# A change to a kernel

A Trainium2 kernel in raw Bass. Each change is traced through the code before it is run; then its result is given, and at the end why.

## The inputs

From the reference program:

~~~python
D_MODEL = 1024
BATCH = 1
SEQ = 512
DEPTH = 1
CHUNK = 64
Q_BLOCK = 128
D_CONV = D_MODEL // 2
CONV_WIDTH = 31
N_DIFF_HEADS = 4
DIFF_HEAD_DIM = 64
VALUE_HEAD_DIM = 2 * DIFF_HEAD_DIM
D_ATTN = N_DIFF_HEADS * VALUE_HEAD_DIM
D_IN = 2 * D_CONV + 3 * D_ATTN
REL_BUCKETS = 32
REL_MAX_DIST = 128
N_EXPERTS = 32
TOP_K = 4
D_FF = D_MODEL
SWIGLU_LIMIT = 7.0
SWIGLU_ALPHA = 1.702
MOE_BLOCK = 128
EPS = 1e-5
kernel_name = "hybrid_conv_diffattn_moe_block"
_drawn_inputs = setup_inputs
def setup_inputs(seed: int = 0) -> dict:
    key = jax.random.key(seed)
    ks = jax.random.split(key, 21)
    f32 = jnp.float32
    def nrm(k, shape, scale):
        return jax.random.normal(k, shape, f32) * scale
    return {
        "x": nrm(ks[0], (BATCH, SEQ, D_MODEL), 1.0),
        "norm_mix_g": 1.0 + nrm(ks[1], (DEPTH, D_MODEL), 0.02),
        "w_in": nrm(ks[2], (DEPTH, D_MODEL, D_IN), D_MODEL ** -0.5),
        "conv_w": nrm(ks[3], (DEPTH, CONV_WIDTH, D_CONV), CONV_WIDTH ** -0.5),
        "conv_b": nrm(ks[4], (DEPTH, D_CONV), 0.01),
        "conv_ln_g": 1.0 + nrm(ks[5], (DEPTH, D_CONV), 0.02),
        "conv_ln_b": nrm(ks[6], (DEPTH, D_CONV), 0.01),
        "q_norm_g": 1.0 + nrm(ks[7], (DEPTH, 2, DIFF_HEAD_DIM), 0.02),
        "k_norm_g": 1.0 + nrm(ks[8], (DEPTH, 2, DIFF_HEAD_DIM), 0.02),
        "lambda_qk": nrm(ks[9], (DEPTH, 4, DIFF_HEAD_DIM), 0.1),
        "subln_g": 1.0 + nrm(ks[10], (DEPTH, VALUE_HEAD_DIM), 0.02),
        "rel_bias": nrm(ks[11], (REL_BUCKETS, N_DIFF_HEADS), 0.5),
        "w_out": nrm(ks[12], (DEPTH, D_CONV + D_ATTN, D_MODEL), (D_CONV + D_ATTN) ** -0.5),
        "norm_ffn_g": 1.0 + nrm(ks[13], (DEPTH, D_MODEL), 0.02),
        "router_w": nrm(ks[14], (DEPTH, D_MODEL, N_EXPERTS), D_MODEL ** -0.5),
        "router_b": nrm(ks[15], (DEPTH, N_EXPERTS), 0.01),
        "w_gate_up": nrm(ks[16], (DEPTH, N_EXPERTS, D_MODEL, 2 * D_FF), D_MODEL ** -0.5),
        "b_gate_up": nrm(ks[17], (DEPTH, N_EXPERTS, 2 * D_FF), 0.01),
        "w_down": nrm(ks[18], (DEPTH, N_EXPERTS, D_FF, D_MODEL), D_FF ** -0.5),
        "b_down": nrm(ks[19], (DEPTH, N_EXPERTS, D_MODEL), 0.01),
    }
def setup_inputs(seed=0):
    import zlib
    import numpy as np
    out = dict(_drawn_inputs(seed))
    spreads = {}
    factors = {'conv_b': 3.393, 'conv_ln_b': 3.882, 'router_b': 3.047, 'b_gate_up': 8.0, 'b_down': 8.0}
    for name, (base, spread) in spreads.items():
        noise = np.random.default_rng([zlib.crc32(name.encode()), seed]).standard_normal(out[name].shape)
        drawn = base * np.exp(spread * noise) if base else spread * noise
        out[name] = __import__('jax').numpy.asarray(drawn.astype(out[name].dtype))
    for name, factor in factors.items():
        out[name] = (out[name] * factor).astype(out[name].dtype)
    return out
~~~

## The kernel

This version passes the check below. Parts that the changes do not touch are left out, as marked.

~~~python
import math
from contextlib import ExitStack
import concourse.bass as bass
from concourse import mybir
F32 = mybir.dt.float32
F32R = mybir.dt.float32r
I32 = mybir.dt.int32
U32 = mybir.dt.uint32
ALU = mybir.AluOpType
ACT = mybir.ActivationFunctionType
AX = mybir.AxisListType
P = 128
S, D = 512, 1024
T, KT = S // P, D // P
# ... lines 15 to 17 left out
BUCKETS, CHUNK = 32, 64
E, TOPK, FF = 32, 4, 1024
# ... lines 20 to 24 left out
EXTRA = S * TOPK // P
ITEMS = E + EXTRA
PLACES = ITEMS + 4
NOWHERE = 1 << 20
REL = S + P
CW = 2048
RING, FRONT_RING, HI = 12, 6, 3
N_FRONT = 14
AHEAD = 3
PER_ITEM = 12
UP, DOWN = 8, 4
PE_TAPS = CW // P
def bucket_onehot():
    import numpy as np
    half = BUCKETS // 2
# ... lines 40 to 52 left out
def build(nc, x, norm_mix_g, w_in, conv_w, conv_b, conv_ln_g, conv_ln_b, q_norm_g, k_norm_g,
# ... lines 54 to 56 left out
    with ctx:
        base = (nc.sbuf_base + 63) // 64 * 64
        def at(name, shape, dt, offset):
            return nc.alloc_sbuf_tensor_at(name, shape, dt, offset=base + offset)
        def sem(name):
            return ctx.enter_context(nc.semaphore(name))
        ring = at("ring", [P, RING, CW], F32, 0)
        wlo = at("wlo", [P, RING, CW], F32R, 0)
        whi = at("whi", [P, HI, CW], F32R, RING * CW * 4)
        c0 = (RING + HI) * CW * 4
        diag = at("diag", [P, PE_TAPS, P], F32, 5 * CW * 4)
        ident = at("ident", [P, P], F32, c0)
        ident_r = at("ident_r", [P, P], F32R, c0 + 512)
# ... lines 70 to 75 stand in the diff
        rb = at("rb", [P, E], F32, c0 + 5120)
        iota_e = at("iota_e", [P, E], F32, c0 + 5248)
        row_e = at("row_e", [P, E], F32, c0 + 5376)
        cw_sb = at("cw_sb", [P, 4, TAPS], F32, c0 + 5504)
        vecs = at("vecs", [P, 40], F32, c0 + 6016)
        thr = vecs[:, 28:29]
# ... lines 82 to 90 left out
        item_e = at("item_e", [P, PLACES], F32, c0 + 6368)
        item_e_i = at("item_e_i", [1, PLACES], I32, c0 + 6592)
        item_row_i = at("item_row_i", [1, PLACES], I32, c0 + 6816)
        last_item_i = at("last_item_i", [1, 2], I32, c0 + 7040)
        slots = at("slots", [P, 5, 2], I32, c0 + 7072)
        slots_moved = at("slots_moved", [P, 4, 2], I32, c0 + 5504)
        r0 = c0 + 7168
# ... lines 98 to 129 left out
        qk_ss = at("qk_ss", [P, 2, 32], F32, c0 + 3072)
        qk_rstd = at("qk_rstd", [P, 2, 32], F32, c0 + 3328)
        att = at("att", [P, 2, 8], F32, c0 + 3584)
        inv_sum = at("inv_sum", [P, T * H], F32, c0 + 3648)
        hn = at("hn", [P, T, D], F32, r0 + 49152)
        hnT = at("hnT", [P, 2, KT * P], F32, r0 + 66048)
        g_ffn = at("g_ffn", [P, D], F32, r0 + 74240)
# ... lines 137 to 144 stand in the diff
        payload = at("payload", [P, T, TOPK, 2], I32, k0 + 3520)
        idx8 = at("idx8", [P, 8], U32, k0 + 3776)
        top8 = at("top8", [P, T, 8], F32, k0 + 3808)
        f96 = at("f96", [P, 24], F32, k0 + 3936)
# ... lines 149 to 158 stand in the diff
        aT_hi = at("aT_hi", [P, KT, P], F32R, r0 + 28672)
        aT_lo = at("aT_lo", [P, KT, P], F32R, r0 + 32768)
        gate = at("gate", [P, FF], F32, r0 + 36864)
# ... lines 162 to 168 left out
        gateT = at("gateT", [E, T, P], F32, r0 + 66048)
        psum = ctx.enter_context(nc.psum_tensor("psum", [P, 8 * 512], F32))
        def bank(i, n=1):
            return psum[:, i * 512:(i + n) * 512]
# ... lines 173 to 176 left out
        slot_loaded = [sem(f"slot_loaded{s}") for s in range(RING)]
# ... lines 178 to 188 left out
        hi_ready, lo_ready, chunk_used = sem("hi_ready"), sem("lo_ready"), sem("chunk_used")
# ... lines 190 to 205 left out
        out_done, h1_done, payload_made = sem("out_done"), sem("h1_done"), sem("payload_made")
        ss2_done, hn_ready, hnT_done, hnT_evac, logits_done = (
            sem("ss2_done"), sem("hn_ready"), sem("hnT_done"), sem("hnT_evac"), sem("logits_done"))
        top_ready, gate_exp, mask_ready, rank_done, pay_ready, rows_scattered = (
            sem("top_ready"), sem("gate_exp"), sem("mask_ready"), sem("rank_done"), sem("pay_ready"),
            sem("rows_scattered"))
        e96_ready, count_done, flag_ready, prefix_done, tables_ready, items_done, items_ready = (
            sem("e96_ready"), sem("count_done"), sem("flag_ready"), sem("prefix_done"), sem("tables_ready"),
            sem("items_done"), sem("items_ready"))
        bhl_hi, bhl_ready = sem("bhl_hi"), sem("bhl_ready")
        sel0_ready, slot0_done, slot0_ready = sem("sel0_ready"), sem("slot0_done"), sem("slot0_ready")
        first_slots = [sem(f"first_slots{n}") for n in range(4)]
        xg_cleared, next_slots, xg_loaded, move_step, gates_ready, y_scattered, y_free = (
            sem("xg_cleared"), sem("next_slots"), sem("xg_loaded"), sem("move_step"), sem("gates_ready"),
            sem("y_scattered"), sem("y_free"))
        xgT_done, xgT_hi, xgT_ready = sem("xgT_done"), sem("xgT_hi"), sem("xgT_ready")
# ... lines 222 to 224 left out
        aT_done, aT_hi_done, aT_ready, y_ready = (
            sem("aT_done"), sem("aT_hi_done"), sem("aT_ready"), sem("y_ready"))
        gd_ready, gdT_done, gdT_evac, bias_dn_done, bias_dn_added, bhl_pad = (
# ... lines 228 to 233 stand in the diff
        FIRST_PE_TAP = TAPS - PE_TAPS
        dve_taps = [(c, w) for w in range(TAPS) for c in (0, 1)]
        dve_taps += [(2, 0), (3, 0)] + [(c, w) for w in range(1, FIRST_PE_TAP) for c in (2, 3)]
        dve_taps += [(2, w) for w in range(FIRST_PE_TAP, TAPS)]
        DVE_TAPS = len(dve_taps)
        MEAN, CENTRE, SQUARE, VARIANCE, DEVIATION, NORM, SILU, SPLIT, FIRST_TILE = 6, 6, 6, 7, 7, 8, 8, 9, 10
# ... lines 240 to 246 stand in the diff
        def slot(number):
            return (number + FRONT_RING) % RING
        def loads(body, number):
            return (body + number // PER_ITEM + FRONT_USES[slot(number)] + 1) * 16
        def chunk(body, number):
            return body * PER_ITEM + number + N_FRONT
        def hi_of(number):
            return (number + N_FRONT) % HI
        FIRST_HI = HI
# ... lines 256 to 258 left out
        def _(sp):
            for t in range(T):
                sp.dma_start(h1[:, t, :], x[t * P:(t + 1) * P, :]).then_inc(x_loaded[t], 16)
            for c in range(N_FRONT):
# ... lines 263 to 268 left out
                if c >= FRONT_RING:
                    sp.wait_ge(chunk_used, max(b for b in range(c) if FRONT_SLOT[b] == FRONT_SLOT[c]) + 1)
# ... lines 271 to 279 left out
                sp.dma_start(ring[:, FRONT_SLOT[c], :].rearrange("p (k n) -> p k n", k=parts),
                             src.rearrange("(k p) n -> p k n", p=P)).then_inc(slot_loaded[FRONT_SLOT[c]], 16)
            def load_up(number, expert, k):
                sp.dma_start(ring[:, slot(number), :], w_gate_up[expert, k * P:(k + 1) * P, :]
                             ).then_inc(slot_loaded[slot(number)], 16)
            def load_down(number, expert, j):
                src = w_down[expert, j * 2 * P:(j + 1) * 2 * P, :].rearrange("(k p) n -> p k n", p=P)
                sp.dma_start(ring[:, slot(number), :].rearrange("p (k n) -> p k n", k=2),
                             src).then_inc(slot_loaded[slot(number)], 16)
            sp.wait_ge(pv_done, len(units))
            for m in range(2 * UP + DOWN):
                if m == PER_ITEM - 3:
                    sp.wait_ge(hn_stored, 16 * T)
                if m == PER_ITEM - 1:
                    sp.wait_ge(xg_loaded, 16)
                if m >= PER_ITEM:
                    sp.wait_ge(chunk_used, chunk(0, m) - PER_ITEM + 1)
                elif m >= FRONT_RING:
                    last = max(c for c in range(N_FRONT) if FRONT_SLOT[c] == slot(m))
                    sp.wait_ge(chunk_used, last + 1)
# ... lines 300 to 326 left out
        def _(pool):
# ... lines 328 to 377 left out
            pool.wait_ge(chunk_used, N_FRONT)
            nc.gpsimd.iota(slot_no[:, :], pattern=[[1, P]], base=1, channel_multiplier=0,
                           allow_small_or_imprecise_dtypes=True).then_inc(e96_ready, 1)
            pool.wait_ge(e96_ready, 1)
            nc.gpsimd.iota(token_no[:, :], pattern=[[P, T]], base=-NOWHERE, channel_multiplier=1,
                           allow_small_or_imprecise_dtypes=True).then_inc(e96_ready, 1)
            pool.wait_ge(e96_ready, 2)
            late = 2
            for b in range(3):
                for numbers, first, step in ((e96, 0, 1), (r96, P * (b + 1), S)):
                    nc.gpsimd.iota(numbers[b * E:(b + 1) * E, :], pattern=[[0, P]], base=first, channel_multiplier=step,
                                   allow_small_or_imprecise_dtypes=True).then_inc(e96_ready, 1)
                    late += 1
# ... lines 391 to 397 stand in the diff
                    pool.wait_ge(xgT_done, 2 * n)
                pool.sem_inc(pool_passed, 1)
                pool.indirect_dma_start(
                    out=xg[:, :], out_offset=None, in_=hn_rows,
                    in_offset=bass.IndirectOffsetOnAxis(ap=index, axis=0), bounds_check=last_token,
                    oob_is_err=False).then_inc(xg_loaded, 16)
            def scatter_rows(t):
                pool.wait_ge(pay_ready, t + 1)
                for j in range(TOPK):
                    pool.indirect_dma_start(
                        out=slot_table, out_offset=bass.IndirectOffsetOnAxis(ap=dest[:, t, j:j + 1], axis=0),
                        in_=payload[:, t, j, :], in_offset=None, bounds_check=E * S - 1,
# ... lines 410 to 422 stand in the diff
                pool.wait_ge(y_ready, n + 1)
                pool.sem_inc(pool_passed, 1)
                pool.indirect_dma_start(
                    out=out, out_offset=bass.IndirectOffsetOnAxis(ap=slots[:, place, 0:1], axis=0),
                    in_=y_sb[:, :], in_offset=None, bounds_check=last_token,
                    oob_is_err=False, compute_op=ALU.add).then_inc(y_scattered, 16)
                pool.wait_ge(y_scattered, (n + 1) * 16)
                pool.sem_inc(y_free, 1)
            def move_slots(b):
                steps = 4 * (b - 1)
                token, gate = slice(0, 1), slice(1, 2)
                COPY = nc.gpsimd.tensor_copy
                COPY(slots_moved[:, :, token], slots[:, 1:5, token]).then_inc(move_step, 1)
                COPY(slots_moved[:, :, gate].bitcast(F32), slots[:, 1:5, gate].bitcast(F32)).then_inc(move_step, 1)
                pool.wait_ge(move_step, steps + 2)
                pool.sem_inc(pool_passed, 1)
                COPY(slots[:, 0:4, token], slots_moved[:, :, token]).then_inc(move_step, 1)
                COPY(slots[:, 0:4, gate].bitcast(F32), slots_moved[:, :, gate].bitcast(F32)).then_inc(move_step, 1)
# ... lines 441 to 453 left out
            pool.wait_ge(items_ready, 1)
            last = pool.value_load(last_item_i[0:1, 0:1], min_val=E - 1, max_val=ITEMS - 1)
            with pool.Fori(1, last) as b:
# ... lines 457 to 463 stand in the diff
                pool.dma_start(slots[:, 4, :], slot_table[bass.ds(row_after, P), :]).then_inc(next_slots, 16)
            before_last = pool.value_load(last_item_i[0:1, 1:2], min_val=E - 2, max_val=ITEMS - 2)
# ... lines 466 to 470 left out
        def _(act):
# ... lines 472 to 484 left out
            def hi_front(c):
                act.wait_ge(slot_loaded[FRONT_SLOT[c]], 16 * FRONT_SLOT[:c + 1].count(FRONT_SLOT[c]))
                if c >= HI:
                    act.wait_ge(chunk_used, c - HI + 1)
                nc.scalar.activation(whi[:, c % HI, :], ring[:, FRONT_SLOT[c], :], ACT.Copy).then_inc(hi_ready, 1)
            hi_front(0)
            act.wait_ge(gmix_loaded, 16)
            for k in range(KT):
                act.wait_ge(xT_done, k + 1)
                nc.scalar.activation(uT_hi[:, k, :], bank(k), ACT.Copy, scale=gmix[:, k:k + 1]).then_inc(uhi_done, 1)
            hi_front(1)
            hi_front(2)
            nc.scalar.activation(ident_r[:, :], ident[:, :], ACT.Copy).then_inc(cast_step, 1)
            for h in range(H):
                act.wait_ge(brow_done, h + 1)
                nc.scalar.activation(rows_st[:, h, 0:512], bank(ROW_BANK[h]), ACT.Copy).then_inc(brow_evac, 1)
            nc.scalar.activation(rows_st[:, :, 512:REL], bank(5).rearrange("p (h c) -> p h c", h=H), ACT.Copy).then_inc(brow_evac, 1)
            hi_front(3)
            def diagonals():
                act.wait_ge(cw_ready, 1)
                act.wait_ge(chunk_used, 6)
# ... lines 506 to 509 left out
            act.wait_ge(chunk_used, 2)
# ... lines 511 to 515 left out
            act.wait_ge(chunk_used, 4)
# ... lines 517 to 579 left out
            def silu():
# ... lines 581 to 585 left out
                nc.scalar.activation(uT_hi[:, 0:4, :], ln_tmp[:, :, :], ACT.Copy).then_inc(conv_hi, 1)
# ... lines 587 to 589 left out
            for i in range(len(units)):
# ... lines 591 to 596 left out
                nc.scalar.activation(pdT[:, i % 2, 0:(qb + 1) * P], bank(4)[:, 0:(qb + 1) * P],
                                     ACT.Copy).then_inc(pdT_evac, 1)
# ... lines 599 to 610 left out
            for t in range(T):
                act.wait_ge(oT_done, t + 1)
                nc.scalar.activation(uT_hi[:, 4:8, t * P:(t + 1) * P], bank(t).rearrange("p (h c) -> p h c", h=H),
                                     ACT.Copy, scale=sg).then_inc(oT_hi, 1)
            def root(t):
                act.wait_ge(h1_done, t + 1)
                nc.scalar.activation(hn[:, t, :], h1[:, t, :], ACT.Square, accum_out=ss2[:, t:t + 1]).then_inc(act_step, 1)
                act.wait_ge(act_step, T + t + 1)
                nc.scalar.activation(rstd2[:, t:t + 1], ss2[:, t:t + 1], ACT.Sqrt, bias=eps, scale=1.0 / D).then_inc(ss2_done, 1)
            def turned(t):
# ... lines 621 to 623 left out
                nc.scalar.activation(hnT[:, t % 2, :], bank(0, 2), ACT.Copy).then_inc(hnT_evac, 1)
            def store(t):
                act.wait_ge(hn_ready, t + 1)
                act.dma_start(hn_rows[t * P:(t + 1) * P, :], hn[:, t, :]).then_inc(hn_stored, 16)
            def gates_exp(t):
# ... lines 629 to 634 stand in the diff
            store(0)
            root(2)
# ... lines 637 to 642 left out
            turned(3)
            store(2)
# ... lines 645 to 659 stand in the diff
                    nc.scalar.activation(xT_hi[:, half * 4:half * 4 + 4, :], bank(6 + half), ACT.Copy).then_inc(xgT_hi, 1)
            def sigmoid(n):
                act.wait_ge(gate_ready, n + 1)
                if not (isinstance(n, int) and n == 0):
                    act.wait_ge(act_ready, n)
                nc.scalar.activation(sig[:, :], gate[:, :], ACT.Silu, scale=ALPHA).then_inc(sig_ready, 1)
            def aT_out(n):
                for half in range(2):
                    act.wait_ge(aT_done, 2 * n + half + 1)
                    nc.scalar.activation(aT_hi[:, half * 4:half * 4 + 4, :], bank(6 + half), ACT.Copy,
                                         scale=1.0 / ALPHA).then_inc(aT_hi_done, 1)
            def y_out(n, used, place=0):
                act.wait_ge(chunk_used, used)
                act.wait_ge(gates_ready, n + 1 - place)
                act.wait_ge(y_free, n + 1)
                nc.scalar.activation(y_sb[:, :], bank(4, 2), ACT.Copy,
                                     scale=slots[:, place, 1:2].bitcast(F32)).then_inc(y_ready, 1)
            def body(b, first=False):
                for k in range(2 if first else 0, 3):
                    hi_item(b, UP + k)
                if not first:
                    y_out(b - 1, chunk(b - 1, 2 * UP + DOWN))
                for k in range(3, UP):
                    hi_item(b, UP + k)
                aT_out(b)
                for j in range(3):
                    hi_item(b, 2 * UP + j)
# ... lines 687 to 702 stand in the diff
            sigmoid(0)
            for t in range(T):
                act.wait_ge(bias_dn_added, t + 1)
                act.dma_start(out[t * P:(t + 1) * P, :], h1[:, t, :]).then_inc(out_stored, 16)
            xgT_out(1)
            body(0, first=True)
            act.wait_ge(items_ready, 1)
            last = act.value_load(last_item_i[0:1, 0:1], min_val=E - 1, max_val=ITEMS - 1)
            with act.Fori(1, last) as b:
                body(b)
# ... lines 713 to 721 left out
        def _(dve):
            steps = 0
            def link(ins):
                nonlocal steps
                steps += 1
                ins.then_inc(dve_step, 1)
                dve.wait_ge(dve_step, steps)
            TT = nc.vector.tensor_tensor
            TS = nc.vector.tensor_scalar
            STT = nc.vector.scalar_tensor_tensor
            COPY = nc.vector.tensor_copy
            nc.vector.memset(spare, 1.0).then_inc(table_set, 1)
            nc.vector.memset(eps, EPS).then_inc(eps_set, 1)
            for t in range(T):
                dve.wait_ge(rstd1_root, t + 1)
                link(nc.vector.reciprocal(rstd1[:, t:t + 1], rstd1[:, t:t + 1]))
                TS(xs[:, t, :], h1[:, t, :], rstd1[:, t:t + 1], None, ALU.mult).then_inc(xs_done, 1)
            dve.wait_ge(tab_loaded, 32)
            for h in range(H):
                COPY(tab_b[:, h, :], tab[:, h:h + 1].to_broadcast([BUCKETS, P])).then_inc(tab_ready, 1)
            def lo_front(c):
                dve.wait_ge(hi_ready, c + 1)
                TT(wlo[:, FRONT_SLOT[c], :], ring[:, FRONT_SLOT[c], :], whi[:, c % HI, :].bitcast(F32),
                   ALU.subtract).then_inc(lo_ready, 1)
            lo_front(0)
            for k in range(KT):
                dve.wait_ge(uhi_done, k + 1)
                STT(out=uT_lo[:, k, :], in0=bank(k), scalar=gmix[:, k:k + 1], in1=uT_hi[:, k, :].bitcast(F32),
                    op0=ALU.mult, op1=ALU.subtract).then_inc(u_ready, 1)
# ... lines 751 to 754 left out
            nc.vector.tensor_reduce(out=lam2[:, :], in_=lprod[:, :, :], axis=AX.X, op=ALU.add).then_inc(lam_sum, 1)
# ... lines 756 to 847 left out
            def conv_lo():
                dve.wait_ge(conv_hi, 1)
                TT(uT_lo[:, 0:4, :], ln_tmp[:, :, :], uT_hi[:, 0:4, :].bitcast(F32), ALU.subtract).then_inc(mix_conv, 1)
            def add_tile(j):
# ... lines 852 to 854 left out
                else:
                    dve.wait_ge(chunk_used, 10 + n + 1)
                cols = slice(n * 512, (n + 1) * 512)
                TT(h1[:, t, cols], bank(7), h1[:, t, cols], ALU.add).then_inc(h1_conv, 1)
# ... lines 859 to 879 left out
            for t in range(T):
                v = o_tok[:, t, :].rearrange("p (h d) -> p h d", d=DV)
                TT(v, v, rstdo[:, t * H:(t + 1) * H].unsqueeze(2).to_broadcast([P, H, DV]), ALU.mult).then_inc(o_scaled, 1)
            add_tile(2 * T - 2)
            for t in range(T):
                cols = slice(t * P, (t + 1) * P)
                dve.wait_ge(oT_hi, t + 1)
                STT(out=uT_lo[:, 4:8, cols], in0=bank(t).rearrange("p (h c) -> p h c", h=H), scalar=sg,
                    in1=uT_hi[:, 4:8, cols].bitcast(F32), op0=ALU.mult, op1=ALU.subtract).then_inc(mix_attn, 1)
            lo_front(13)
            add_tile(2 * T - 1)
            def add_rest(t):
                if t < T - 1:
                    dve.wait_ge(out_done, t + 1)
                else:
                    dve.wait_ge(chunk_used, N_FRONT)
                if t == 0:
                    dve.wait_ge(h1_conv, 2 * T)
                TT(h1[:, t, :], bank(4 + 2 * (t % 2), 2), h1[:, t, :], ALU.add).then_inc(h1_done, 1)
            def normalise(t):
                dve.wait_ge(ss2_done, t + 1)
                if t == 0:
                    dve.wait_ge(g_ffn_loaded, 16)
# ... lines 903 to 910 stand in the diff
                TS(gates[:, t, 4:5], top8[:, t, 0:1], -1.0, None, ALU.mult).then_inc(top_ready, 1)
                link(nc.vector.max_index(out=idx8[:, :], in_max=top8[:, t, :], in_values=lg[:, t, :]))
                link(COPY(gates[:, t, 8:12], idx8[:, 0:4]))
                link(TT(ones_of, iota_e[:, :].unsqueeze(1).to_broadcast([P, TOPK, E]),
# ... lines 915 to 921 stand in the diff
                    dve.wait_ge(e96_ready, 2)
# ... lines 923 to 933 stand in the diff
                link(nc.vector.reciprocal(gates[:, t, 6:7], gates[:, t, 5:6]))
                if t == 0:
                    dve.wait_ge(payload_made, 1)
# ... lines 937 to 947 stand in the diff
            normalise(1)
            add_rest(2)
            normalise(2)
            choose(0)
            add_rest(3)
# ... lines 953 to 971 stand in the diff
                link(TS(f96[0:96, 0:1], f96[0:96, 20:21], 1.0, None, ALU.mult))
# ... lines 973 to 1005 stand in the diff
                    STT(out=aT_lo[:, half * 4:half * 4 + 4, :], in0=bank(6 + half).rearrange("p (k c) -> p k c", k=4),
                        scalar=1.0 / ALPHA, in1=aT_hi[:, half * 4:half * 4 + 4, :].bitcast(F32), op0=ALU.mult,
                        op1=ALU.subtract).then_inc(aT_ready, 1)
            def pick(n, dst, ready, used):
                if not (isinstance(n, int) and n == 0):
                    dve.wait_ge(used, n)
                col = item_e[:, n:n + 1] if isinstance(n, int) else item_e[:, bass.ds(n, 1)]
                TS(dst[:, :], expert_of[:, :], col, None, ALU.is_equal).then_inc(ready, 1)
            def clip(n):
# ... lines 1015 to 1019 left out
                TS(gate[:, :], gu[:, 0, :], LIMIT, None, ALU.min).then_inc(gate_ready, 1)
                TS(lin[:, :], gu[:, 1, :], LIMIT, -LIMIT, ALU.min, ALU.max).then_inc(lin_ready, 1)
            def act_out(n):
# ... lines 1023 to 1026 left out
                STT(out=act_sb[:, :], in0=lin[:, :], scalar=1.0, in1=sig[:, :], op0=ALU.add,
                    op1=ALU.mult).then_inc(act_ready, 1)
            def body(b, first=False):
# ... lines 1030 to 1034 left out
                lo_item(b, UP + 2)
                lo_item(b, UP + 3)
                pick(b + 1, sel_up, sel_up_ready, up_done)
                for k in range(4, UP):
                    lo_item(b, UP + k)
                split_aT(b)
                lo_item(b, 2 * UP + 0)
                lo_item(b, 2 * UP + 1)
                clip(b + 1)
# ... lines 1044 to 1054 stand in the diff
                    dve.wait_ge(bhl_hi, 1)
                    TT(b_hl[E:2 * E, :], b_raw[E:2 * E, :], b_hl[E:2 * E, :].bitcast(F32),
                       ALU.subtract).then_inc(bhl_ready, 1)
                    dve.wait_ge(items_ready, 1)
                    pick(0, sel_up, sel_up_ready, None)
            dve.wait_ge(bhl_ready, 1)
            lo_item(0, UP + 0)
            clip(0)
            for t in range(T):
                dve.wait_ge(bias_dn_done, t + 1)
                TT(h1[:, t, :], bank(4 + 2 * (t % 2), 2), h1[:, t, :], ALU.add).then_inc(bias_dn_added, 1)
# ... lines 1066 to 1078 left out
        def _(pe):
            MM = nc.tensor.matmul
# ... lines 1081 to 1091 left out
            def bias_row(h):
                MM(bank(ROW_BANK[h]), tab_b[:, h, :], oneh[:, 0:512], start=True, stop=True)
                MM(bank(5)[:, h * P:(h + 1) * P], tab_b[:, h, :], oneh[:, 512:REL], start=True, stop=True).then_inc(brow_done, 1)
# ... lines 1095 to 1104 left out
            for c in range(4):
                pe.wait_ge(lo_ready, c + 1)
# ... lines 1107 to 1250 left out
            def out_rows(t):
# ... lines 1252 to 1254 left out
                if t >= 2:
                    pe.wait_ge(h1_done, t - 1)
                o = 4 + 2 * (t % 2)
                half_rows(bank(o), 12, t, chunk_used if t == T - 1 else None)
                if t == 0:
                    pe.wait_ge(lo_ready, N_FRONT)
                half_rows(bank(o + 1), 13, t, chunk_used if t == T - 1 else out_done)
            def turn_hn(t):
                pe.wait_ge(hn_ready, t + 1)
                if t >= 1:
                    pe.wait_ge(hnT_evac, t)
                for k in range(KT):
                    ins = nc.tensor.transpose(bank(0, 2)[:, k * P:(k + 1) * P], hn[:, t, k * P:(k + 1) * P], ident[:, :])
                ins.then_inc(hnT_done, 1)
            def logits(t):
                pe.wait_ge(hnT_evac, t + 1)
                if t >= 1:
                    pe.wait_ge(h1_done, min(t + 2, T))
                for k in range(KT):
                    ins = MM(bank(LOGITS[t])[:, 0:E], hnT[:, t % 2, k * P:(k + 1) * P], rw[:, k, :],
                             start=(k == 0), stop=(k == KT - 1))
                ins.then_inc(logits_done, 1)
# ... lines 1277 to 1294 stand in the diff
            out_rows(2)
            logits(0)
# ... lines 1297 to 1331 stand in the diff
                else:
                    pe.wait_ge(aT_ready, 2 * (n - 1))
                for half in range(2):
                    for k in range(4):
                        ins = nc.tensor.transpose(bank(6 + half)[:, k * P:(k + 1) * P],
                                                  xg[:, (half * 4 + k) * P:(half * 4 + k + 1) * P], ident[:, :])
                    ins.then_inc(xgT_done, 1)
            def transpose_act(n):
                pe.wait_ge(act_ready, n + 1)
                pe.wait_ge(xgT_ready, 2 * (n + 2))
# ... lines 1342 to 1346 left out
            def use_up(body, number, k):
                pe.wait_ge(lo_ready, chunk(body, number) + 1)
# ... lines 1349 to 1353 left out
                ins.then_inc(chunk_used, 1)
# ... lines 1355 to 1366 left out
            def use_down(body, number, j):
                pe.wait_ge(lo_ready, chunk(body, number) + 1)
# ... lines 1369 to 1375 left out
                ins.then_inc(chunk_used, 1)
            def body(b, first=False):
# ... lines 1378 to 1385 left out
                pe.wait_ge(aT_ready, 2 * (b + 1))
                if not first:
# ... lines 1388 to 1402 stand in the diff
            transpose_xg(1)
            pe.wait_ge(xgT_ready, 4)
            body(0, first=True)
            last = pe.value_load(last_item_i[0:1, 0:1], min_val=E - 1, max_val=ITEMS - 1)
            with pe.Fori(1, last) as b:
                body(b)
# ... lines 1409 to 1434 left out
~~~

## The check

Each version is built for the chip and then run in the instruction-level simulator with its race detector on. The run must end, and the outputs must be finite and agree with the reference within bounds. A version can fail by a data race, a semaphore race, a deadlock, NaN or inf, wrong values, a read of memory that it has not written, or a refusal by the build. The simulator fills memory that was never written with NaN and refuses most reads of bytes that still belong to an earlier tile.

## Change 1, to the kernel above

~~~diff
--- before.py
+++ after.py
@@ -70,6 +70,8 @@
         tri = at("tri", [P, P], F32, c0 + 1024)
         inv_dc = at("inv_dc", [P, P], F32, c0 + 1536)
         ones = at("ones", [P, P], F32, c0 + 2048)
+        tri_r = at("tri_r", [P, P], F32R, c0 + 512)
+        ones_r = at("ones_r", [P, P], F32R, c0 + 1536)
         expert_of = at("expert_of", [P, P], F32, c0 + 2560)
         sel_up = at("sel_up", [P, P], F32R, c0 + 3072)
         rw = at("rw", [P, KT, E], F32, c0 + 4096)
@@ -137,8 +139,10 @@
         k0 = r0 + 78336
         lg = at("lg", [P, T, E], F32, k0)
         onehj = at("onehj", [P, 2, TOPK, E], F32, c0 + 3072)
+        onehj_late = at("onehj_late", [P, 2, TOPK, E], F32, r0 + 74240)
         prod = at("prod", [P, TOPK, E], F32, k0 + 1024)
         mask = at("mask", [P, T, 3, E], F32, k0 + 1536)
+        mask_r = at("mask_r", [P, T, E], F32R, c0 + 5504)
         pos = at("pos", [P, E], F32, k0 + 3072)
         gates = at("gates", [P, T, 16], F32, k0 + 3200)
         dest = at("dest", [P, T, TOPK], I32, k0 + 3456)
@@ -149,10 +153,11 @@
         slot0_i = at("slot0_i", [P, 4], I32, k0 + 4096)
         e96 = at("e96", [96, P], F32, r0 + 28672)
         r96 = at("r96", [96, P], F32, r0 + 29184)
-        sel0 = at("sel0", [P, T, AHEAD, P], F32, r0 + 20480)
-        slot_no = at("slot_no", [P, P], F32, r0 + 26624)
-        token_no = at("token_no", [P, T], F32, r0 + 27136)
-        rank0 = at("rank0", [P, T, 4], F32, r0 + 27168)
+        slot_no = at("slot_no", [P, P], F32, r0 + 29696)
+        token_no = at("token_no", [P, T], F32, r0 + 30208)
+        rank0 = at("rank0", [P, T, 4], F32, r0 + 30240)
+        sel_rows = at("sel_rows", [P, T, P], F32, r0 + 30720)
+        sel0 = at("sel0", [P, T, AHEAD - 1, P], F32, r0 + 45056)
         xg = at("xg", [P, D], F32, r0 + 16384)
         xT_hi = at("xT_hi", [P, KT, P], F32R, r0 + 20480)
         xT_lo = at("xT_lo", [P, KT, P], F32R, r0 + 24576)
@@ -228,6 +233,7 @@
             sem("gd_ready"), sem("gdT_done"), sem("gdT_evac"), sem("bias_dn_done"), sem("bias_dn_added"),
             sem("bhl_pad"))
         pool_passed = sem("pool_passed")
+        mask_copied = sem("mask_copied")
         out_stored = sem("out_stored")
         W_OUT = [(0, 0), (1, 0), (0, 1), (1, 1)]
         ROW_BANK, U_BANK = (3, 4, 6, 7), (0, 1, 4, 5)
@@ -240,7 +246,7 @@
         TAPS_BESIDE = 5
         PE_TAPS_BESIDE = (0, 4, 4, 4, 4)
         HI13 = FIRST_TILE + T
-        LOGITS, RANKS = (2, 4, 5, 6), (3, 7, 2, 4)
+        LOGITS, RANKS = (2, 4, 5, 0), (3, 3, 2, 4)
         units = [(qb, h) for qb in range(T) for h in range(H)]
         FRONT_SLOT = [0, 1, 2, 3, 4, 5, 0, 1, 2, 3, 4, 0, 1, 2]
         FRONT_USES = [FRONT_SLOT.count(s) for s in range(RING)]
@@ -391,7 +397,7 @@
                     pool.wait_ge(e96_ready, late)
             last_token = pool.to_reg(S - 1)
             def gather(n, index):
-                if isinstance(n, int) and n == 0:
+                if isinstance(n, int) and n == 1:
                     pool.wait_ge(hn_stored, 16 * T)
                     pool.wait_ge(xg_cleared, 1)
                 else:
@@ -410,13 +416,11 @@
                         oob_is_err=False).then_inc(rows_scattered, 16)
             nc.gpsimd.memset(xg[:, :], 0.0).then_inc(xg_cleared, 1)
             pool.wait_ge(slot0_ready, 1)
-            gather(0, slot0_i[:, 0:1])
+            gather(1, slot0_i[:, 1:2])
+            for t in range(T):
+                scatter_rows(t)
+            pool.wait_ge(xgT_done, 2)
             nc.gpsimd.memset(b_hl[2 * E:P, :].bitcast(F32), 0.0).then_inc(bhl_pad, 1)
-            scatter_rows(0)
-            scatter_rows(1)
-            gather(1, slot0_i[:, 1:2])
-            scatter_rows(2)
-            scatter_rows(3)
             gather(2, slot0_i[:, 2:3])
             pool.wait_ge(rows_scattered, 16 * T * TOPK)
             def scatter(n, place):
@@ -457,7 +461,7 @@
                 row_after = pool.value_load(item_row_i[0:1, bass.ds(b + 4, 1)], min_val=0, max_val=E * S - P)
                 gather(b + 2, slots[:, 3, 0:1])
                 scatter(b - 1, 0)
-                pool.wait_ge(xg_loaded, (b + 3) * 16)
+                pool.wait_ge(xg_loaded, (b + 2) * 16)
                 pool.wait_ge(next_slots, b * 16)
                 pool.sem_inc(pool_passed, 1)
                 move_slots(b)
@@ -629,6 +633,10 @@
                 act.wait_ge(top_ready, t + 1)
                 nc.scalar.activation(gates[:, t, 0:4], top8[:, t, 0:4], ACT.Exp, bias=gates[:, t, 4:5],
                                      accum_out=gates[:, t, 5:6]).then_inc(gate_exp, 1)
+            def hi_item(body, number):
+                act.wait_ge(slot_loaded[slot(number)], loads(body, number))
+                act.wait_ge(chunk_used, chunk(body, number) - HI + 1)
+                nc.scalar.activation(whi[:, hi_of(number), :], ring[:, slot(number), :], ACT.Copy).then_inc(hi_ready, 1)
             root(0)
             root(1)
             turned(0)
@@ -645,15 +653,13 @@
             store(3)
             act.wait_ge(chunk_used, N_FRONT)
             gates_exp(1)
+            hi_item(0, 0)
             gates_exp(2)
+            hi_item(0, 1)
             for part in range(2):
                 act.dma_start(b_raw[part * E:(part + 1) * E, :], b_gate_up).then_inc(braw_loaded, 16)
             act.dma_start(b_dn[:, :], b_down).then_inc(braw_loaded, 16)
             gates_exp(3)
-            def hi_item(body, number):
-                act.wait_ge(slot_loaded[slot(number)], loads(body, number))
-                act.wait_ge(chunk_used, chunk(body, number) - HI + 1)
-                nc.scalar.activation(whi[:, hi_of(number), :], ring[:, slot(number), :], ACT.Copy).then_inc(hi_ready, 1)
             def xgT_out(n):
                 for half in range(2):
                     act.wait_ge(xgT_done, 2 * n + half + 1)
@@ -687,16 +693,16 @@
                 xgT_out(b + 2)
                 sigmoid(b + 1)
                 hi_item(b, 2 * UP + 3)
-            for k in range(FIRST_HI):
-                hi_item(0, k)
+            hi_item(0, 2)
+            xgT_out(0)
+            hi_item(0, FIRST_HI)
             act.wait_ge(gdT_done, 1)
-            nc.scalar.activation(gateT[:, :, :], bank(7)[0:E, :].rearrange("p (t c) -> p t c", t=T),
+            nc.scalar.activation(gateT[:, :, :], bank(4)[0:E, :].rearrange("p (t c) -> p t c", t=T),
                                  ACT.Copy).then_inc(gdT_evac, 1)
-            xgT_out(0)
             act.wait_ge(braw_loaded, 48)
             act.wait_ge(hn_stored, 16 * T)
             nc.scalar.activation(b_hl[0:2 * E, :], b_raw[:, :], ACT.Copy).then_inc(bhl_hi, 1)
-            for k in range(FIRST_HI, UP):
+            for k in range(FIRST_HI + 1, UP):
                 hi_item(0, k)
             hi_item(0, UP + 0)
             hi_item(0, UP + 1)
@@ -903,8 +909,10 @@
                 link(nc.vector.reciprocal(rstd2[:, t:t + 1], rstd2[:, t:t + 1]))
                 STT(out=hn[:, t, :], in0=h1[:, t, :], scalar=rstd2[:, t:t + 1], in1=g_ffn[:, :],
                     op0=ALU.mult, op1=ALU.mult).then_inc(hn_ready, 1)
+            def chosen(t):
+                return onehj[:, t] if t < 2 else onehj_late[:, t - 2]
             def choose(t):
-                ones_of = onehj[:, t % 2]
+                ones_of = chosen(t)
                 dve.wait_ge(logits_done, t + 1)
                 link(TT(lg[:, t, :], bank(LOGITS[t])[:, 0:E], rb[:, :], ALU.add))
                 link(nc.vector.max(out=top8[:, t, :], in_=lg[:, t, :]))
@@ -915,7 +923,8 @@
                         gates[:, t, 8:12].unsqueeze(2).to_broadcast([P, TOPK, E]), ALU.is_equal))
                 link(nc.vector.tensor_reduce(out=mask[:, t, 0, :], in_=ones_of.rearrange("p j e -> p e j"),
                                              axis=AX.X, op=ALU.add))
-                COPY(mask[:, t, 1:3, :], mask[:, t, 0:1, :].to_broadcast([P, 2, E])).then_inc(mask_ready, 1)
+                COPY(mask_r[:, t, :], mask[:, t, 0, :]).then_inc(mask_ready, 1)
+                COPY(mask[:, t, 1:3, :], mask[:, t, 0:1, :].to_broadcast([P, 2, E])).then_inc(mask_copied, 1)
             def first_slot(t):
                 dve.wait_ge(rank_done, t + 1)
                 if t == 0:
@@ -923,11 +932,12 @@
                 link(STT(out=rank0[:, t, 0:AHEAD], in0=bank(RANKS[t])[:, 0:AHEAD], scalar=1.0, in1=mask[:, t, 0, 0:AHEAD],
                          op0=ALU.add, op1=ALU.mult))
                 for e in range(AHEAD):
-                    TS(sel0[:, t, e, :], slot_no[:, :], rank0[:, t, e:e + 1], None, ALU.is_equal).then_inc(sel0_ready, 1)
+                    TS(sel_rows[:, t, :] if e == 0 else sel0[:, t, e - 1, :], slot_no[:, :], rank0[:, t, e:e + 1], None,
+                       ALU.is_equal).then_inc(sel0_ready, 1)
             def place(t):
                 dve.wait_ge(rank_done, t + 1)
                 link(TT(pos[:, :], bank(RANKS[t])[:, 0:E], row_e[:, :], ALU.add))
-                link(TT(prod[:, :, :], onehj[:, t % 2], pos[:, :].unsqueeze(1).to_broadcast([P, TOPK, E]), ALU.mult))
+                link(TT(prod[:, :, :], chosen(t), pos[:, :].unsqueeze(1).to_broadcast([P, TOPK, E]), ALU.mult))
                 link(nc.vector.tensor_reduce(out=gates[:, t, 12:16], in_=prod[:, :, :], axis=AX.X, op=ALU.add))
                 link(COPY(dest[:, t, :], gates[:, t, 12:16]))
                 dve.wait_ge(gate_exp, t + 1)
@@ -937,11 +947,22 @@
                 TS(payload[:, t, :, 1].bitcast(F32), gates[:, t, 0:4], gates[:, t, 6:7], None, ALU.mult).then_inc(pay_ready, 1)
             def dense_gates(t):
                 dve.wait_ge(pay_ready, t + 1)
-                link(TT(prod[:, :, :], onehj[:, t % 2],
+                link(TT(prod[:, :, :], chosen(t),
                         payload[:, t, :, 1].bitcast(F32).unsqueeze(2).to_broadcast([P, TOPK, E]), ALU.mult))
                 nc.vector.tensor_reduce(out=lg[:, t, :], in_=prod[:, :, :].rearrange("p j e -> p e j"),
                                         axis=AX.X, op=ALU.add).then_inc(gd_ready, 1)
                 dve.wait_ge(gd_ready, t + 1)
+            COPY(tri_r[:, :], tri[:, :])
+            COPY(ones_r[:, :], ones[:, :])
+            def lo_item(body, number):
+                dve.wait_ge(hi_ready, chunk(body, number) + 1)
+                TT(wlo[:, slot(number), :], ring[:, slot(number), :], whi[:, hi_of(number), :].bitcast(F32),
+                   ALU.subtract).then_inc(lo_ready, 1)
+            def split_xgT(n):
+                for half in range(2):
+                    dve.wait_ge(xgT_hi, 2 * n + half + 1)
+                    TT(xT_lo[:, half * 4:half * 4 + 4, :], bank(6 + half).rearrange("p (k c) -> p k c", k=4),
+                       xT_hi[:, half * 4:half * 4 + 4, :].bitcast(F32), ALU.subtract).then_inc(xgT_ready, 1)
             add_rest(0)
             normalise(0)
             add_rest(1)
@@ -953,19 +974,21 @@
             place(0)
             normalise(3)
             first_slot(0)
+            choose(1)
             dense_gates(0)
-            choose(1)
-            place(1)
+            choose(2)
             first_slot(1)
-            dense_gates(1)
-            choose(2)
-            place(2)
+            lo_item(0, 0)
             first_slot(2)
             choose(3)
             first_slot(3)
+            place(1)
+            place(2)
+            split_xgT(0)
+            dense_gates(1)
             place(3)
             dve.wait_ge(slot0_done, 1)
-            TS(slot0_i[:, 0:AHEAD], bank(1)[:, 496:496 + AHEAD], float(NOWHERE), None, ALU.add).then_inc(slot0_ready, 1)
+            TS(slot0_i[:, 1:AHEAD], bank(1)[:, 497:496 + AHEAD], float(NOWHERE), None, ALU.add).then_inc(slot0_ready, 1)
             def flags():
                 dve.wait_ge(count_done, 1)
                 link(TT(f96[0:96, 20:21], bank(5)[0:96, 128:129], thr[0:96], ALU.is_gt))
@@ -973,33 +996,21 @@
                 nc.vector.memset(item_e[:, ITEMS:PLACES], 0.0).then_inc(flag_ready, 1)
             def places():
                 dve.wait_ge(prefix_done, 1)
-                link(COPY(f96[0:96, 1:2], bank(6)[0:96, 128:129]))
+                link(COPY(f96[0:96, 1:2], bank(4)[0:96, 128:129]))
                 TS(f96[0:96, 4:20], iota_e[0:96, 0:16], f96[0:96, 1:2], f96[0:96, 0:1], ALU.is_equal,
                    ALU.mult).then_inc(tables_ready, 1)
                 COPY(item_e[:, 0:E], iota_e[:, :]).then_inc(tables_ready, 1)
             def items():
                 dve.wait_ge(items_done, 1)
-                COPY(item_e[:, E:ITEMS], bank(0)[:, 128:144]).then_inc(tables_ready, 1)
+                COPY(item_e[:, E:ITEMS], bank(5)[:, 128:144]).then_inc(tables_ready, 1)
                 COPY(item_row_i[0:1, 0:E], row_e[0:1, :]).then_inc(tables_ready, 1)
-                COPY(item_row_i[0:1, E:ITEMS], bank(0)[0:1, 160:176]).then_inc(tables_ready, 1)
+                COPY(item_row_i[0:1, E:ITEMS], bank(5)[0:1, 160:176]).then_inc(tables_ready, 1)
                 nc.vector.memset(item_row_i[0:1, ITEMS:PLACES], 0).then_inc(tables_ready, 1)
                 for i in range(2):
-                    TS(last_item_i[0:1, i:i + 1], bank(0)[0:1, 208:209], float(E - 1 - i), None, ALU.add).then_inc(tables_ready, 1)
+                    TS(last_item_i[0:1, i:i + 1], bank(5)[0:1, 208:209], float(E - 1 - i), None, ALU.add).then_inc(tables_ready, 1)
                 dve.wait_ge(flag_ready, 1)
                 dve.wait_ge(tables_ready, 8)
                 COPY(item_e_i[0:1, :], item_e[0:1, :]).then_inc(items_ready, 1)
-            flags()
-            dense_gates(2)
-            dense_gates(3)
-            def lo_item(body, number):
-                dve.wait_ge(hi_ready, chunk(body, number) + 1)
-                TT(wlo[:, slot(number), :], ring[:, slot(number), :], whi[:, hi_of(number), :].bitcast(F32),
-                   ALU.subtract).then_inc(lo_ready, 1)
-            def split_xgT(n):
-                for half in range(2):
-                    dve.wait_ge(xgT_hi, 2 * n + half + 1)
-                    TT(xT_lo[:, half * 4:half * 4 + 4, :], bank(6 + half).rearrange("p (k c) -> p k c", k=4),
-                       xT_hi[:, half * 4:half * 4 + 4, :].bitcast(F32), ALU.subtract).then_inc(xgT_ready, 1)
             def split_aT(n):
                 for half in range(2):
                     dve.wait_ge(aT_hi_done, 2 * n + half + 1)
@@ -1044,11 +1055,12 @@
                 lo_item(b, 2 * UP + 2)
                 split_xgT(b + 2)
                 lo_item(b, 2 * UP + 3)
+            flags()
+            lo_item(0, 1)
             places()
-            lo_item(0, 0)
+            dense_gates(2)
+            dense_gates(3)
             items()
-            lo_item(0, 1)
-            split_xgT(0)
             for k in range(2, UP):
                 lo_item(0, k)
                 if k == FIRST_HI:
@@ -1277,18 +1289,32 @@
             def ranks(t):
                 if t == 0:
                     pe.wait_ge(mix_attn, T)
+                if t == 1:
+                    pe.wait_ge(sel0_ready, AHEAD)
                 for s in range(t):
                     pe.wait_ge(mask_ready, s + 1)
-                    MM(bank(RANKS[t])[:, 0:E], ones[:, :], mask[:, s, 0, :], start=(s == 0), stop=False)
+                    MM(bank(RANKS[t])[:, 0:E], ones_r[:, :], mask_r[:, s, :], start=(s == 0), stop=False)
                 pe.wait_ge(mask_ready, t + 1)
-                MM(bank(RANKS[t])[:, 0:E], tri[:, :], mask[:, t, 0, :], start=(t == 0), stop=True).then_inc(rank_done, 1)
+                MM(bank(RANKS[t])[:, 0:E], tri_r[:, :], mask_r[:, t, :], start=(t == 0), stop=True).then_inc(rank_done, 1)
             def first_slots_of(t):
-                for e in range(AHEAD):
+                for e in range(1, AHEAD):
                     pe.wait_ge(sel0_ready, AHEAD * t + e + 1)
-                    ins = MM(bank(1)[:, 496 + e:497 + e], sel0[:, t, e, :], token_no[:, t:t + 1],
-                             start=(t == 0 and e == 0), stop=(t == T - 1 and e == AHEAD - 1))
+                    ins = MM(bank(1)[:, 496 + e:497 + e], sel0[:, t, e - 1, :], token_no[:, t:t + 1],
+                             start=(t == 0 and e == 1), stop=(t == T - 1 and e == AHEAD - 1))
                 if t == T - 1:
                     ins.then_inc(slot0_done, 1)
+            def first_rows(t):
+                pe.wait_ge(sel0_ready, AHEAD * t + 1)
+                pe.wait_ge(hn_ready, t + 1)
+                if t == 0:
+                    pe.wait_ge(h1_done, T)
+                for half in range(2):
+                    for k in range(4):
+                        d = (half * 4 + k) * P
+                        ins = MM(bank(6 + half)[:, k * P:(k + 1) * P], hn[:, t, d:d + P], sel_rows[:, t, :],
+                                 start=(t == 0 and k == 0), stop=(t == T - 1 and k == 3))
+                    if t == T - 1:
+                        ins.then_inc(xgT_done, 1)
             out_rows(0)
             out_rows(1)
             turn_hn(0)
@@ -1297,35 +1323,42 @@
             turn_hn(1)
             out_rows(3)
             ranks(0)
+            turn_hn(2)
             logits(1)
-            turn_hn(2)
             turn_hn(3)
+            logits(2)
             ranks(1)
-            logits(2)
             logits(3)
-            first_slots_of(0)
-            first_slots_of(1)
+            first_rows(0)
             ranks(2)
-            first_slots_of(2)
+            first_rows(1)
             ranks(3)
-            first_slots_of(3)
+            first_rows(2)
+            first_rows(3)
             for t in range(T):
-                ins = MM(bank(5)[0:96, 128:129], mask[:, t, :, :].rearrange("p r e -> p (r e)"), ones[:, 0:1],
-                         start=(t == 0), stop=(t == T - 1))
-            ins.then_inc(count_done, 1)
-            pe.wait_ge(flag_ready, 1)
-            MM(bank(6)[0:96, 128:129], tri[0:96, 0:96], f96[0:96, 0:1], start=True, stop=True).then_inc(prefix_done, 1)
-            pe.wait_ge(tables_ready, 2)
-            pe.wait_ge(e96_ready, 8)
-            MM(bank(0)[:, 128:145], e96[:, :], f96[0:96, 4:21], start=True, stop=True)
-            MM(bank(0)[:, 160:177], r96[:, :], f96[0:96, 4:21], start=True, stop=True)
-            MM(bank(0)[:, 192:209], ones[0:96, :], f96[0:96, 4:21], start=True, stop=True).then_inc(items_done, 1)
-            pe.wait_ge(gd_ready, T)
-            for t in range(T):
-                ins = nc.tensor.transpose(bank(7)[0:E, t * P:(t + 1) * P], lg[:, t, :], ident[:, :])
-            ins.then_inc(gdT_done, 1)
+                first_slots_of(t)
+            def counts():
+                pe.wait_ge(mask_copied, T)
+                for t in range(T):
+                    ins = MM(bank(5)[0:96, 128:129], mask[:, t, :, :].rearrange("p r e -> p (r e)"), ones[:, 0:1],
+                             start=(t == 0), stop=(t == T - 1))
+                ins.then_inc(count_done, 1)
+            def prefix():
+                pe.wait_ge(flag_ready, 1)
+                MM(bank(4)[0:96, 128:129], tri[0:96, 0:96], f96[0:96, 0:1], start=True, stop=True).then_inc(prefix_done, 1)
+            def item_table():
+                pe.wait_ge(tables_ready, 2)
+                pe.wait_ge(e96_ready, 8)
+                MM(bank(5)[:, 128:145], e96[:, :], f96[0:96, 4:21], start=True, stop=True)
+                MM(bank(5)[:, 160:177], r96[:, :], f96[0:96, 4:21], start=True, stop=True)
+                MM(bank(5)[:, 192:209], ones[0:96, :], f96[0:96, 4:21], start=True, stop=True).then_inc(items_done, 1)
+            def turn_gates():
+                pe.wait_ge(gd_ready, T)
+                for t in range(T):
+                    ins = nc.tensor.transpose(bank(4)[0:E, t * P:(t + 1) * P], lg[:, t, :], ident[:, :])
+                ins.then_inc(gdT_done, 1)
             def transpose_xg(n):
-                pe.wait_ge(xg_loaded, (n + 1) * 16)
+                pe.wait_ge(xg_loaded, n * 16)
                 if isinstance(n, int) and n < 2:
                     if n == 1:
                         pe.wait_ge(xgT_ready, 2)
@@ -1388,15 +1421,21 @@
                     pe.wait_ge(y_ready, b)
                 for j in range(DOWN):
                     use_down(b, 2 * UP + j, j)
-            pe.wait_ge(items_ready, 1)
-            pe.wait_ge(gdT_evac, 1)
-            transpose_xg(0)
+            counts()
             pe.wait_ge(xgT_ready, 2)
             for k in range(UP):
                 use_up(0, k, k)
+                if k == 0:
+                    prefix()
+                if k == 1:
+                    item_table()
+                if k == 3:
+                    turn_gates()
             pe.wait_ge(bhl_ready, 1)
             pe.wait_ge(bhl_pad, 1)
             bias_up(0)
+            pe.wait_ge(items_ready, 1)
+            pe.wait_ge(gdT_evac, 1)
             for t in range(T):
                 bias_down(t)
             pe.wait_ge(bias_dn_added, T)
~~~

### Trace

1. The diff, in order.
 - `tri_r` (c0+512) lies on `ident_r`, and `ones_r` (c0+1536) on `inv_dc`.
 - `onehj_late` is r0+74240, 1024 bytes, on `g_ffn`. `mask_r` is c0+5504, 512 bytes, on `cw_sb` and `slots_moved`.
 - `slot_no`, `token_no`, `rank0`, `sel_rows` move to r0+29696..32768. `sel0` takes r0+45056..49152.
 - New semaphore `mask_copied`. LOGITS=(2,4,5,0), RANKS=(3,3,2,4).
 - Pool: gather 0 is dropped, gather 1 comes first, and xg_loaded counts fall by 16.
 - ACT: `hi_item(0,0..2)` move earlier, then `xgT_out(0)`, `hi_item(0,3)`, and gateT from bank 4.
 - DVE: new order of choose, first_slot, place, `lo_item(0,0)` and `split_xgT(0)`. The tables come from banks 4 and 5.
 - PE: `first_rows` builds item 0's transposed rows in banks 6 and 7 straight from `hn`. Counts, prefix, item table and gate transposes run around `use_up(0, k)`.

2. Are the small aliases written in time? `COPY(tri_r)` and `COPY(ones_r)` carry no increment. PE reads them after `mask_ready` 1, which a later DVE instruction raises, and the Trainium skill's ScalarE/VectorE queue is strict FIFO. The last readers of `ident_r` and `inv_dc` are in omitted lines, so nothing is claimed about them. `slots_moved` is written only in Pool's loop after `items_ready`, long after the rank matmuls. `onehj_late` is first written by `choose(2)`; DVE's last `g_ffn` read, `normalise(3)`, is earlier, and the `link` waits in `first_slot(0)` and `choose(1)` stand between them. Where `b_raw` and `b_dn` lie is left out.

3. Is the moved scratch disjoint? e96 28672..29184, r96 ..29696, slot_no ..30208, token_no 30208..30224, rank0 30240..30304, sel_rows 30720..32768: no overlap. xT_hi/xT_lo at 20480..28672 no longer meet sel0. aT_hi at 28672 is written after `aT_done`, which PE raises behind all reads of e96, r96 and sel_rows.

4. Banks up to the ranks. `logits(1)` writes bank 4 after h1_done 3, so `add_rest(2)` has read banks 4 and 5. `logits(2)` in bank 5 waits for h1_done 4. `logits(3)` in bank 0 waits for hnT_evac 4. `ranks(1)` reuses bank 3 and waits for sel0_ready 3, raised after `place(0)` and after `first_slot(0)` read bank 3. `ranks(2)` in bank 2 follows mask_ready 3, so `choose(0)` is past; `ranks(3)` in bank 4 likewise follows `choose(1)`. `turned(3)` overwrites hnT[1] after hnT_done 4, which sits behind `logits(1)`.

5. `first_rows`: t=0 waits for h1_done 4, so banks 6 and 7 have been emptied by `add_rest(3)`. Start falls on k=0 of t=0 in each bank; the other k find clear bits and overwrite, then t=1..3 accumulate, as the Trainium skill's PSUM page describes. Both operands are F32 and cover 128 partitions. The result is hn transposed times the selection, giving xgT. A column without a token is zero. `b_hl` is written over something guarded by hn_stored; ACT does it after `xgT_out(0)` and Pool after xgT_done 2, so the new `hn` reads are finished.

6. Do the gather counts agree? Gathers 1 and 2 give 32; body b=1 issues gather 3, giving 48 = (1+2)*16. `transpose_xg(1)` waits for 16 and `transpose_xg(2)` for 32. Gather 2 waits for xgT_done 4, so its increments cannot fill the count of gather 1. SP's `wait_ge(xg_loaded, 16)` at m=11 is met by gather 1 without needing chunk 11.

7. Deadlock? ACT `hi_item(0,2)` needs chunk_used 14. `xgT_out(0)` needs first_rows(3), which needs sel0_ready 10 from DVE's `first_slot(3)`, ahead of `split_xgT(0)`. `hi_item(0,3)` needs chunk_used 15, from `use_up(0,0)`, which needs lo_ready 15 and xgT_ready 2, both available. `prefix` needs flags, and DVE runs `flags()` before `lo_item(0,1)`. `turn_gates` after k=3 needs chunk 3's halves and gd_ready 4, both obtainable before ACT waits for `gdT_done`. No cycle is seen.

8. Banks 4 and 5 for the tables. `prefix` in bank 4 waits for flag_ready, behind DVE's `place(3)` read of bank 4. `turn_gates` waits for gd_ready 4, behind `places()`. `counts` in bank 5 waits for mask_copied 4, behind `choose(2)`. `item_table` waits for tables_ready 2, behind the flag read. These close.

9. What orders `use_up(0,0)` against the low banks? An up chunk is [128, 2048], four banks of output. Banks 4 and 5 hold y, 6 and 7 the transposes, and `bias_down` uses 4..7 while the up sums may still be unread. So the up product occupies banks 0..3, although its matmul lines are left out.
 - Before `use_up(0,0)`, PE waits for mask_copied 4, xgT_ready 2 and lo_ready 15.
 - DVE's reads up to `split_xgT(0)`: bank 0 in `choose(3)`, bank 3 in `place(1)`, bank 2 in `place(2)`. All precede xgT_ready 2.
 - Bank 1 holds the slot sums at columns 497 and 498. Their reader is `TS(slot0_i[:, 1:AHEAD], bank(1)[:, 497:496 + AHEAD], ...)`.

10. Where does that reader stand? DVE order is `split_xgT(0)`, `dense_gates(1)`, `place(3)`, wait slot0_done, then the TS. Xgt_ready 2 is raised before it. Lo_ready 15 comes from `lo_item(0,0)`, earlier still. Mask_copied 4 comes from `choose(3)`, also earlier. `slot0_done` makes DVE follow PE, not the reverse. The old PE code waited for flag_ready, raised after this TS, ahead of every up matmul. The new code has that wait only in `prefix()`, called after `use_up(0,0)` is issued.

11. Could an omitted line close it? The wait printed in `use_up` is lo_ready; the five hidden lines before `ins.then_inc` show no sign of another, and no printed semaphore is raised between the TS and `flags()` except `slot0_ready`, which Pool consumes. Timing is adverse too. After xgT_ready 2, PE needs only chunk 0, already split, while DVE has `dense_gates(1)` and the linked chain of `place(3)` to run. PE therefore writes bank 1 over the sums, or collides with the read. The overwritten sums would also make wrong gather indices for items 1 and 2.

12. Weighing: the sums in bank 1 are read by VectorE with nothing holding back TensorE's first up-projection write to that bank. This is present on every schedule as a missing order. Wrong gathered rows would be the consequence, met later than the race. The other reuses close, apart from unseen buffer addresses. The forecast is a data race on PSUM bank 1.

Verdict before the run: it fails with a data race (chance of passing: 9 in 100).

### Result

The version failed with a data race.

~~~text
PsumBankConflict: PSUM bank conflict (core 0): DVE READ(psum) and the earlier PE WRITE(psum) both use PSUM bank 1, partitions 0-31, and nothing orders them: the earlier instruction is PE instruction #1088 and engine DVE is only synchronized with PE instructions through #1078.
Prior Instruction I-3682 :  PE Matmult out=[dt.float32@psum_set+512:[[4096, 128], [1, 512]]] in=[dt.float32r@wlo_50_set+12800:[[24576, 128], [1, 512]], dt.float32r@xT_hi_134_set:[[1024, 128], [1, 128]]] start_tensor_calc=False stop_tensor_calc=False tile_size=(128, 128) tile_position=(0, 0) 
Current Instruction I-2132 : DVE TensorScalarPtr wait:S[slot0_done]>=1 out=[dt.int32@slot0_i_125_set+1:[[4, 128], [1, 2]]] in=[dt.float32@psum_set+1009:[[4096, 128], [1, 2]], 1048576] op0=AluOpType.add reverse0=False op1=AluOpType.bypass reverse1=False apply_transpose=False is_tensor_scalar_addr=False is_scalar_tensor_tensor=False is_tensor_tensor_scan=False negate_second_output=False  update:S[slot0_ready]++1
~~~

## Trying a fix

Step 10 found this fault: the DVE read I-2132 is the `slot0_i` copy from PSUM bank 1, and PE #1088 (I-3682) is the up-projection write. PE must wait for `slot0_ready` 1, which the copy raises, before `use_up(0, 0)`; the new DVE order can stay.

~~~diff
--- before.py
+++ after.py
@@ -1424,4 +1424,5 @@
             counts()
             pe.wait_ge(xgT_ready, 2)
+            pe.wait_ge(slot0_ready, 1)
             for k in range(UP):
                 use_up(0, k, k)
~~~

`slot0_ready` rises once, when the copy has read bank 1, so every up matmul follows it. No cycle appears: `place(3)` needs `rank_done` 4 and `gate_exp` 4, and the copy needs `slot0_done`, all produced before PE's new wait or on ACT before `hi_item(0, 2)`. Bank 0, 2 and 3 readers already precede `xgT_ready` 2. The remaining risk is a second fault in unseen buffers that share bytes with `sel0` or `onehj_late`. Chance of passing: 85 in 100.

The patched version passed the check.

The run confirms that `pe.wait_ge(slot0_ready, 1)` removes the race, with no deadlock and no second fault in the simulator; the patched version was not run on a chip. The patch cures the fault and keeps the change's reuse of banks and `first_rows`. It gives up the overlap of the first up chunk with `dense_gates(1)` and `place(3)`. The `slot0_i` copy moved above `split_xgT(0)` would be another place, which no run tested.

## Why change 1 failed

The rule that decides the case comes from the Trainium skill's PSUM page and the message: two engines that touch one bank and quadrant must be ordered, whatever columns they use. Before the change, `pe.wait_ge(flag_ready, 1)` and `pe.wait_ge(items_ready, 1)` stood ahead of the first up product, and DVE raises both after the copy. A chip can be harmed as well, by a collision or by overwritten sums and wrong gather indices.

The trace in hindsight. The forecast was right, and steps 9 to 11 decided it. Step 9 inferred banks 0..3 from the chunk's width and the uses of banks 4..7, since the matmul lines are left out; the message confirms bank 1 for the reported matmul. Step 11 leaned on five hidden lines of `use_up` holding no other wait; the race shows that no such wait covers this read.

Step 1 is false in "`hi_item(0,0..2)` move earlier": only 0 and 1 move earlier, and `hi_item(0, 2)` stays after `gates_exp(3)`. It also lists `sel_rows` as moved, but that buffer is new. Step 4 is false in "`ranks(2)` in bank 2 follows mask_ready 3": only its last matmul waits for 3. Its first matmul there waits for 1, behind the 2 that `ranks(1)` waited for; both counts are raised after `choose(0)` has read bank 2, so the conclusion stands. The recounts hold: 15 for `lo_ready`, 14 and 15 for `chunk_used`, 10 for `sel0_ready`, 48 for `xg_loaded`. Step 2 left open the last readers of `ident_r` and `inv_dc`; the patched version keeps both aliases and passed the check.

To carry over. When a change moves a later phase's matmuls ahead of a wait, list each PSUM bank and quadrant they write. For the last earlier access there by VectorE and by ScalarE, read or write, find a semaphore raised by that access or by a later compute instruction of the same engine that the matmuls still wait on, directly or through another engine.
